# A change to a kernel

A Trainium2 kernel in raw Bass. Each change is traced through the code before it is run; then its result is given, and at the end why.

## The inputs

From the reference program:

~~~python
D_MODEL = 1024
BATCH = 1
SEQ = 512
DEPTH = 2
GRID_W = 64
CTX_LEN = 256
EPS = 1e-6
POOL_WINDOWS = (2, 4, 8, 16)
POOL_GROUPS = len(POOL_WINDOWS)
POOL_GROUP_DIM = D_MODEL // 8
POOL_WIDTH = POOL_GROUPS * POOL_GROUP_DIM
SGU_HEADS = 4
SGU_HEAD_DIM = D_MODEL // 8
SGU_WIDTH = SGU_HEADS * SGU_HEAD_DIM
CHUNK = 128
AB_IN = 2 * POOL_WIDTH + 3 * SGU_WIDTH
AB_MIX = POOL_WIDTH + SGU_WIDTH
FNET_HEADS = 4
FNET_HEAD_DIM = D_MODEL // 8
FNET_WIDTH = FNET_HEADS * FNET_HEAD_DIM
MLA_HEADS = 8
QK_NOPE = 64
QK_ROPE = 32
V_DIM = 64
Q_LORA = D_MODEL // 4
KV_LORA = D_MODEL // 8
MLA_WIDTH = MLA_HEADS * V_DIM
CD_IN = 2 * FNET_WIDTH + Q_LORA + KV_LORA + QK_ROPE + MLA_WIDTH
CD_MIX = FNET_WIDTH + MLA_WIDTH
ROPE_AXIS = QK_ROPE // 2
ROPE_BASE = 10000.0
Q_BLOCK = 128
ALPHA = (2 * DEPTH) ** 0.25
BETA = (8 * DEPTH) ** -0.25
N_EVEN = (DEPTH + 1) // 2
N_ODD = DEPTH // 2
CHUNK_2 = 64
HEAD_DIM = 64
N_HEADS_TOTAL = D_MODEL // HEAD_DIM
N_HEADS_B = N_HEADS_TOTAL // 4
def setup_inputs(seed=0):
    out = dict(first_inputs(seed))
    for name, value in second_inputs(seed + 1).items():
        if name != "x":
            out[name + "_2"] = value
    return out
def setup_inputs(seed=0):
    import zlib
    import numpy as np
    out = dict(_drawn_inputs(seed))
    spreads = {}
    factors = {'ctx': 8.0,
     'c_ctx': 5.279,
     'ab_b_mod': 8.0,
     'ab_pool_scale': 8.0,
     'ab_sgu_b': 8.0,
     'cd_b_mod': 8.0,
     'cd_q_norm': 8.0,
     'cd_kv_norm': 8.0,
     'cd_w_q_up': 6.632,
     'diff_lambda_k1_2': 8.0,
     'rel_bias_2': 2.681}
    for name, (base, spread) in spreads.items():
        noise = np.random.default_rng([zlib.crc32(name.encode()), seed]).standard_normal(out[name].shape)
        drawn = base * np.exp(spread * noise) if base else spread * noise
        out[name] = __import__('jax').numpy.asarray(drawn.astype(out[name].dtype))
    for name, factor in factors.items():
        out[name] = (out[name] * factor).astype(out[name].dtype)
    return out
~~~

## The kernel

This version passes the check below. Parts that the changes do not touch are left out, as marked.

~~~python
from contextlib import ExitStack
import math
import numpy as np
import concourse.bass as bass
from concourse import mybir
F32 = mybir.dt.float32
F32R = mybir.dt.float32r
ACT = mybir.ActivationFunctionType
ALU = mybir.AluOpType
AX = mybir.AxisListType
P = 128
D = 1024
KT = D // P
L = 512
LC = 256
LA = L + LC
NT = L // P
NC = LC // P
BANK = 512
# ... lines 20 to 52 left out
STARTS = {0: 0, 1: 512, 3: 896, 2: 1024}
SW = 1280
# ... lines 55 to 75 left out
    def __init__(self, sem, step=1):
        self.sem, self.step, self.count, self.values = sem, step, 0, {}
    def mark(self, event):
        self.count += self.step
        self.values[event] = self.count
        return self.sem, self.step
# ... lines 82 to 90 left out
class Ring:
    def __init__(self, slots):
        self.slots, self.at = list(slots), 0
    def take(self):
        self.at += 1
        return self.slots[(self.at - 1) % len(self.slots)]
    def take_pair(self):
        if self.at % 2:
# ... lines 99 to 102 left out
def weight_plan():
# ... lines 104 to 111 left out
    for ch, (c0, n) in enumerate(CD_CHUNKS):
# ... lines 113 to 117 left out
    for layer in range(DEPTH):
        for f in (1, 2):
            if f == 2:
                for c, (_, pieces) in enumerate(MIX_CHUNKS):
                    add(("mix_in", layer, c), "w_in_2", layer, "pieces", pieces, CW, True)
                for c in range(4):
                    add((("mix", layer), c), "w_out_2", layer, "rows", 256 * c, 2, True)
# ... lines 125 to 130 left out
def mix_streams():
    bands = [(h, t) for p in (0, 1) for t in range(NT) for h in (2 * p, 2 * p + 1)] + [(h, t) for t in range(NT) for h in (4, 5)]
    diffs = [(h, t) for p in (0, 1) for t in range(NT) for h in (2 * p, 2 * p + 1)]
    streams = {}
    for letter, name, items in (("a", "band_scores", bands), ("b", "band_turn", bands), ("c", "band_values", bands), ("d", "diff_scores", diffs),
                                ("e", "diff_weights", diffs), ("f", "diff_turn", diffs), ("g", "diff_values", diffs)):
        streams[letter] = [(name, i, *item) for i, item in enumerate(items)]
# ... lines 138 to 144 stand in the diff
    for c in range(2, len(MIX_CHUNKS)):
        dense.append(("chunk", c))
        if MIX_CHUNKS[c][0][0] == "V":
            dense += [("project_v", c, t, piece) for t in range(NT) for piece in range(2)]
            streams["k"] += [("keep_v", c, t) for t in range(NT)]
        else:
            dense += [("project", c, part, piece) for part in range(2) for piece in range(4)]
            streams["k"] += [("keep", c, part) for part in range(2)]
# ... lines 153 to 155 left out
    for letter, name, n in (("m", "assemble_norm", NT), ("l", "assemble_gain", NT), ("y", "out_end", NT), ("q", "square", NT - 1), ("r", "turn", NT - 1)):
        streams[letter] = [(name, t) for t in range(n)]
    streams["n"], streams["o"] = ([("assemble_turn", t, part) for t in range(NT)] for part in range(2))
    streams["v"] = [("widen",)]
    return streams
MIX_ENGINES = {"chunk": "pe", "project": "pe", "project_v": "pe", "keep": "act", "keep_v": "act", "projected": "pe", "out": "pe", "out_end": "act dve pool", "widen": "pe",
# ... lines 162 to 178 stand in the diff
    order = [next(at[letter]) for letter in MIX_LETTERS[engine]]
    assert all(next(rest, None) is None for rest in at.values())
    return order
# ... lines 182 to 186 left out
def build(nc, A, out):
    ctx = ExitStack()
    names = [0]
    def sb(scope, name, shape, dt=F32):
        names[0] += 1
        return scope.enter_context(nc.sbuf_tensor(f"{name}_{names[0]}", shape, dt))
    with ctx:
        signals = []
        def signal(name, step=1):
            signals.append(Signal(ctx.enter_context(nc.semaphore(name)), step))
            return signals[-1]
# ... lines 198 to 207 left out
        band_landed, stick_landed = signal("band_bias_landed", 16), signal("stick_consts_landed", 16)
        lam_landed, dist_landed = signal("lambda_consts_landed", 16), signal("distances_landed", 16)
        stored = signal("stored", 16)
        psum_full = signal("psum_full")
# ... lines 212 to 225 left out
        scale_made, part_made, h_lo_made = signal("one_plus_scale_made"), signal("scaled_by_dve"), signal("h_lo_made")
        sgu_w_turned, diag_made, v_stats = signal("sgu_w_turned"), signal("gate_diag_made"), signal("v_stats_made")
        v_normed, u_gated_made, mixed = signal("v_normed"), signal("u_gated_made"), signal("mixed")
# ... lines 229 to 235 stand in the diff
        biased_in, ob_step = signal("scores_biased"), signal("subln_step")
        pool_biased = signal("mean_biased_by_pool")
        consts_set, zeroed, pooled = signal("consts_set"), signal("pool_in_zeroed"), signal("pooled")
        rsqrt_made, ln_made, masked, stick_cut = (signal(n) for n in ("rsqrt_made", "ln_made", "band_masked", "stick_masked"))
        bank_of, freed = {}, {}
        psum = ctx.enter_context(nc.psum_tensor("psum", [P, 8 * BANK], F32))
        def bank(b, n=BANK, off=0):
            return psum[:, b * BANK + off:b * BANK + off + n]
        def full(event, n=BANK, off=0):
            return bank(bank_of.get(event, 0), n, off)
        def rows(event, p0, p1, n=BANK, off=0):
# ... lines 247 to 249 left out
        plain_scope = ExitStack()
        w_plain = [[sb(plain_scope, "w_plain", [P, 2048]) for _ in range(2)][1] for _ in range(2)]
        plain_scope.close()
        w_split = [(sb(ctx, "w_hi", [P, 2048], F32R), sb(ctx, "w_lo", [P, 2048], F32R)) for _ in range(2)]
        X = sb(ctx, "X", [P, NT, D])
        probs_scope = ExitStack()
        sb(probs_scope, "first_blocks", [P, 4, L])
        probs = [sb(probs_scope, "probs", [P, LA]) for _ in range(2)]
        probs_scope.close()
        plain_scope = ExitStack()
        main_plain = [sb(plain_scope, "h_plain", [P, KT, L]) for _ in range(2)][1]
        plain_scope.close()
        main_hi = sb(ctx, "h_hi", [P, KT, L], F32R)
# ... lines 263 to 268 stand in the diff
        work_rounded = [sb(rounded_scope, "work_rounded", [P, BANK], F32R) for _ in range(2)]
        rounded_scope.close()
        work = [sb(ctx, "work", [P, BANK]) for _ in range(3)]
        stats = sb(ctx, "stats", [P, 32])
        vec_scope = ExitStack()
        vec_rows = sb(vec_scope, "vec_rows", [NVEC, P])
        vec_scope.close()
        ctx_parts = ExitStack()
        ctx_hi, ctx_lo = sb(ctx_parts, "ctx_hi", [P, KT, LC], F32R), sb(ctx_parts, "ctx_lo", [P, KT, LC], F32R)
        ctx_parts.close()
        keys_scope = ExitStack()
        kT = [sb(keys_scope, "kT", [P, LA]) for _ in range(4)]
        q_rope = sb(keys_scope, "q_rope", [P, 2, L])
        keys_scope.close()
        wide = [sb(ctx, "wide", [P, D]) for _ in range(2)]
        post_g, pre_g = sb(ctx, "post_g", [P, D]), sb(ctx, "pre_g", [P, D])
        first = ExitStack()
# ... lines 286 to 293 left out
        ctx_scope, ab = ExitStack(), ExitStack()
        CTX = sb(ctx_scope, "CTX", [P, NC, D])
        mod_scope = ExitStack()
        mod_w = [sb(mod_scope, "mod_w", [P, KT, CW]) for _ in range(8)]
        mod_scope.close()
        pooled_in = sb(ab, "pool_in", [P, 4, HALO * 3 + LA])
        silu_ga = sb(ab, "silu_ga", [P, 4, LA])
        sums_scope = ExitStack()
        late_sums = sb(sums_scope, "late_mod_w", [P, KT, CW])
        sums_scope.close()
# ... lines 304 to 313 left out
        ab.close()
        ab_tail = ExitStack()
        ab_spare = [(sb(ab_tail, "spare_hi", [P, 2048], F32R), sb(ab_tail, "spare_lo", [P, 2048], F32R)) for _ in range(2)]
        ab_g, ab_b = sb(ab_tail, "g_row", [P, D]), sb(ab_tail, "b_row", [P, D])
        ab_tail.close()
        ctx_scope.close()
        cd = ExitStack()
# ... lines 321 to 331 left out
        fourier = ExitStack()
# ... lines 333 to 337 left out
        fourier.close()
        mla = ExitStack()
# ... lines 340 to 343 left out
        mla.close()
        cd.close()
        cd_tail = ExitStack()
        cd_g, cd_b = sb(cd_tail, "g_row", [P, D]), sb(cd_tail, "b_row", [P, D])
        cd_spare = [(sb(cd_tail, "spare_hi", [P, 2048], F32R), sb(cd_tail, "spare_lo", [P, 2048], F32R)) for _ in range(2)]
        cd_tail.close()
        first.close()
        plain_scope = ExitStack()
        hi_plain, ff_plain = (sb(plain_scope, n, [P, FT, L]) for n in ("ff_room", "ff_plain"))
        plain_scope.close()
        ffn_scope = ExitStack()
        ff_hi = sb(ffn_scope, "ff_hi", [P, FT, L], F32R)
        ff_lo = sb(ffn_scope, "ff_lo", [P, FT, L], F32R)
        ffn_scope.close()
# ... lines 358 to 371 stand in the diff
        sub_g = sb(mix, "subln_g", [P, 64])
        band_bias = sb(mix, "band_bias", [P, 6, 256])
        o_tok = sb(mix, "o_tok", [P, NT, 640])
        stats_mix = sb(mix, "stats_mix", [P, 216])
        mix.close()
        dist, map1 = post_g[:, 0:L], [post_g[:, L:D], pre_g[:, 0:L]]
        v_c_room = v_c[:, :, :].rearrange("p t n -> p (t n)")
        late_slots, squares = [v_c_room[:, 0:L], v_c_room[:, L:D]], v_c_room[:, D:D + 256]
# ... lines 380 to 385 stand in the diff
        for i in range(3):
            feature[i * P] = (q_a[:, i, :], 0.125)
            feature[384 + i * P] = (k_a[:, i, :], 1.0)
            feature[1920 + i * P] = (q_c[:, i, :], 0.125)
# ... lines 390 to 406 left out
        def fast_weights(key, name):
# ... lines 408 to 410 left out
            elif key[0] == "gate":
                parts = [t[:, (n - 4 + 3 * lo) * L:(n - 3 + 3 * lo) * L] for t, lo in ((fast_room, 0), (fast_room, 1), (fast_room_plain, 1))]
# ... lines 413 to 433 left out
        for key, c in CHUNK.items():
            if PLAN[c][5]:
                spare = key[1] - (FT // 2 if key[0][0] == "ffn" else 4) + 2 if key[0] in ("ab_out", "cd") or key[0][0] in ("mix", "ffn") else -1
# ... lines 437 to 440 left out
        def weights(key):
            nk, n = shape_of(CHUNK[key])
            return [t[:, 0:nk * n].rearrange("p (k n) -> p k n", k=nk) for t in split_tiles(key)]
        def split_tiles(key):
# ... lines 445 to 451 left out
            if key[0][0] == "mix":
# ... lines 453 to 502 left out
        def sync_program(sp):
# ... lines 504 to 590 left out
            for i in range(4):
                if i == 2:
                    raws_to(CHUNK["cd_in", 0] + 6)
                at = rows_of(i)
                for k in range(2):
                    sp.dma_start(q_turn[:, k, :, ROPE_AT[i], :], q_heads[k][:, i::4, NOPE:QK]).then_inc(*mla_landed.mark("q_rope"))
                sp.dma_start(rope_c[at, :], A["k_rope_cos"][NOPE:QK, :]).then_inc(*mla_landed.mark("rope"))
                sp.dma_start(rope_s[at, :], A["k_rope_sin"][NOPE:QK, :]).then_inc(*mla_landed.mark("rope"))
                sp.dma_start(swap[at, at], A["k_rope_swap"][NOPE:QK, NOPE:QK]).then_inc(*mla_landed.mark("rope"))
# ... lines 600 to 620 left out
            for layer in range(DEPTH):
                for s in (("ffn", 1, layer), ("mix", layer), ("ffn", 2, layer)):
# ... lines 623 to 627 left out
                    if s[0] == "mix":
# ... lines 629 to 632 left out
                        sp.dma_start(strict[:, :, :], A["k_strict"].rearrange("s p n -> p s n")).then_inc(*stick_landed.mark(layer))
                        sp.dma_start(tri[:, :], A["k_tri"]).then_inc(*stick_landed.mark(layer))
# ... lines 635 to 649 left out
        def tensor_program(pe):
# ... lines 651 to 660 left out
            def mm(o, lhsT, rhs, start, stop):
                return pe.matmul(o, lhsT, rhs, start=start, stop=stop, skip_group_check=True)
# ... lines 663 to 1097 left out
            def ffn(f, layer, before, more):
# ... lines 1099 to 1108 left out
                for q, key in enumerate(fast_keys(f, layer)):
                    banks = {}
                    for product, name, to in FAST_ORDER:
# ... lines 1112 to 1116 left out
                        elif product == 6:
                            pe.wait_ge(*w_lo_made[key, "S2"])
                            if q == 0:
                                pe.wait_ge(*fast_t["lo", s])
# ... lines 1121 to 1139 left out
            def mixing(layer, before):
                s = ("mix", layer)
                proj, soft, stick = Ring([0, 1]), Ring([2, 3, 4]), Ring([5, 6, 7])
# ... lines 1143 to 1161 left out
                for step in MIX_ORDER["pe"]:
# ... lines 1163 to 1168 left out
                    elif kind == "project":
# ... lines 1170 to 1172 left out
                        for k in range(2 * piece, 2 * piece + 2):
                            m = mm3(bank(b), w[0][:, k, j * P:(j + 1) * P], w[1][:, k, j * P:(j + 1) * P], h_hi[0][:, k, :], h_lo[0][:, k, :],
# ... lines 1175 to 1177 left out
                    elif kind == "project_v":
                        _, c, t, piece = step
                        event, w = ("value", s, c, t), weights(chunk[0])
                        b = bank_of[event] if piece else claim(proj.take(), event)
                        for k in range(4 * piece, 4 * piece + 4):
                            m = mm3(bank(b, CW), tokens(h_hi, k, t * P, P), tokens(h_lo, k, t * P, P), w[0][:, k, :], w[1][:, k, :], k == 0,
# ... lines 1184 to 1188 left out
                    elif kind == "band_pair":
                        _, i, h, t = step
                        width = (t + 1) * P
                        pair = [claim(soft.take(), ("as", s, i + odd)) for odd in range(2)]
                        if t == 0:
                            pe.wait_ge(*mix_kept[s, 384 + P * (h // 2)])
                        for odd, b in enumerate(pair):
                            p0 = 64 * odd
                            done(mm(bank(b, width), q_a[p0:p0 + 64, h // 2, t * P:(t + 1) * P], k_a[p0:p0 + 64, h // 2, 0:width], True, True),
                                 ("as", s, i + odd))
                    elif kind == "band_turn":
                        _, i, h, t = step
                        pe.wait_ge(*exp_made["a", s, i])
                        turn_probs(("at", s, i), band_slot(i), t)
                    elif kind == "band_values":
                        _, i, h, t = step
                        b = claim(soft.take(), ("av", s, i))
# ... lines 1206 to 1209 left out
                    elif kind == "diff_scores":
                        _, i, h, t = step
                        width = (t + 1) * P
                        for mp in range(2):
                            p0, blk = 32 * ((2 * h + mp) % 4), (2 * h + mp) // 4
                            b = claim(soft.take(), ("bs", s, i, mp))
                            if h % 2 == t == mp == 0:
                                pe.wait_ge(*mix_kept[s, 1408 + P * blk])
                            done(mm(bank(b, width), q_b[p0:p0 + 32, blk, t * P:(t + 1) * P], k_b[p0:p0 + 32, blk, 0:width], True, True), ("bs", s, i, mp))
# ... lines 1219 to 1222 left out
                    elif kind == "diff_values":
                        _, i, h, t = step
                        b = claim(soft.take(), ("bv", s, i))
# ... lines 1226 to 1229 left out
                    elif kind == "stick_part":
                        _, h, part = step
                        tiles, o = (((0,), 0), ((1, 3), 512), ((2,), 1024))[part]
                        pair = [claim(stick.take(), ("cs", s, h + odd, part)) for odd in range(2)]
                        if part == 0:
                            pe.wait_ge(*mix_kept[s, 2304 + P * (h // 2)])
                        for kt in tiles:
                            for odd, b in enumerate(pair):
                                p0 = 64 * odd
                                m = mm(bank(b, L - kt * P, STARTS[kt] - o), k_c[p0:p0 + 64, h // 2, kt * P:(kt + 1) * P],
                                       q_c[p0:p0 + 64, h // 2, kt * P:L], True, True)
                                if kt == tiles[-1]:
# ... lines 1242 to 1255 stand in the diff
                        pair = [claim(stick.take(), ("cv", s, h + odd)) for odd in range(2)]
                        pe.wait_ge(*mix_kept[s, "v", 1 if h < 2 else 2, NT - 1])
                        pe.wait_ge(*stick_step["weights", s, h])
                        pe.wait_ge(*stick_step["weights", s, h + 1])
                        for kt in range(NT):
                            for odd, b in enumerate(pair):
                                p0 = 64 * odd
                                m = mm(psum[p0:p0 + 64, b * BANK + kt * P:(b + 1) * BANK], v_c[:, kt, (h + odd) * 64:(h + odd + 1) * 64],
                                       stick_ring[odd][1][:, STARTS[kt]:STARTS[kt] + L - kt * P], kt == 0, kt == 3)
                                if kt == 3:
                                    done(m, ("cv", s, h + odd))
                    elif kind == "widen":
                        soft.slots = soft.slots + stick.slots
                    elif kind == "assemble_turn":
                        _, t, part = step
                        k0, k1 = ((0, 3), (3, 5))[part]
                        b = claim(soft.take(), ("ot", s, t, part))
                        if part == 0:
# ... lines 1274 to 1276 left out
                        for k in range(k0, k1):
                            m = pe.transpose(bank(b, P, (k - k0) * P), o_tok[:, t, k * P:(k + 1) * P], ident[:, :])
                        done(m, ("ot", s, t, part))
                    elif kind == "out":
                        _, t, c, h = step
                        if c == h == 0:
                            soft.slots, soft.at = ([2, 3, 4, 5, 6, 7], [4, 5, 6, 7], [6, 7], [0, 1])[t], 0
# ... lines 1284 to 1294 left out
                rot.at = 0
            before = "cd"
            for layer in range(DEPTH):
                ffn(1, layer, before, True)
                mixing(layer, ("ffn", 1, layer))
                ffn(2, layer, ("mix", layer), layer + 1 < DEPTH)
                before = ("ffn", 2, layer)
        def scalar_program(act):
            def spare_free(key):
# ... lines 1304 to 1309 left out
                elif s[0] == "mix":
# ... lines 1311 to 1313 left out
            def split_hi(key):
# ... lines 1315 to 1321 left out
                act.activation(split_tiles(key)[0][:, 0:nk * n], raw[c % 2][:, 0:nk * n], ACT.Copy).then_inc(*w_hi_made.mark(key))
# ... lines 1323 to 1325 left out
            def split_piece(c, i):
# ... lines 1327 to 1330 left out
                at = slice(i * BANK, (i + 1) * BANK)
                act.activation(split_tiles(key)[0][:, at], raw[CHUNK[key] % 2][:, at], ACT.Copy).then_inc(*w_hi_made.mark((key, i)))
# ... lines 1333 to 1347 left out
            def turn(kind, t, hi, off, scale, shift):
# ... lines 1349 to 1358 left out
                act.activation(tokens(hi, slice(0, 4), off, P), wv, ACT.Copy).then_inc(*h_hi_made.mark(event))
# ... lines 1360 to 1362 left out
                act.activation(tokens(hi, slice(4, 8), off, P), wv, ACT.Copy).then_inc(*h_hi_made.mark(event))
            def split_hi_of(event, o, src, ready):
                act.wait_ge(*ready)
                act.activation(o, src, ACT.Copy).then_inc(*h_hi_made.mark(event))
# ... lines 1367 to 1378 left out
            def turn_hi(s, t):
                for h in range(2):
                    event = ("rt", s, t, h)
                    act.wait_ge(*psum_full[event])
                    act.activation(main_hi[:, 4 * h:4 * h + 4, t * P:(t + 1) * P], full(event).rearrange("p (k n) -> p k n", k=4),
                                   ACT.Copy).then_inc(*h_hi_made.mark(event))
# ... lines 1385 to 1417 left out
            def features(p):
# ... lines 1419 to 1426 left out
                act.activation(main_hi[:, k, :], w[:, :], ACT.Copy).then_inc(*h_hi_made.mark(event))
                event = ("xs", p, 1)
                act.wait_ge(*part_made["sum", event])
                act.activation(main_hi[:, k + 1, :], work_tile(event)[:, :], ACT.Copy).then_inc(*h_hi_made.mark(event))
# ... lines 1431 to 1522 left out
            for hd in range(4):
# ... lines 1524 to 1527 left out
                if hd == 1:
                    act.wait_ge(*rope_step["rope", "kr"])
                    for i in range(4):
                        at = rows_of(i)
                        act.activation(kT[i][at, :], krT[at, :], ACT.Copy).then_inc(*keys_shared.mark(i))
# ... lines 1533 to 1601 left out
            def ffn(f, layer, before, more):
# ... lines 1603 to 1613 left out
                def hi_blocks(key, name):
# ... lines 1615 to 1621 left out
                    act.activation(dst, src, ACT.Copy).then_inc(*w_hi_made.mark((key, name)))
                def hi_mixed(key, name):
                    act.wait_ge(*(fast_first if name in ("S1", "S2") else fast_mixed)[key, name])
                    dst, _, src = fast_weights(key, name)
                    act.activation(dst, src, ACT.Copy).then_inc(*w_hi_made.mark((key, name)))
                def keep(q, product, to, name):
                    act.wait_ge(*psum_full["fast", s, q, product])
                    b = bank_of.get(("fast", s, q, to), 0)
                    act.activation(fast_stage(q, name), bank(b, quarter), ACT.Copy).then_inc(*fast_kept.mark((s, q, name)))
                def ff_rounded(c):
                    act.wait_ge(*psum_full["fast", s, len(keys) - 1, 7 if c < 3 else 4])
                    act.wait_ge(*(fast_summed[s, 2 * (c - FAST_FROM) + 1, "end"] if c >= FAST_FROM else gated["up", s, 2 * c + 1, int(c == 0)]))
                    act.activation(ff_hi[:, 2 * c:2 * c + 2, :], ff_plain[:, 2 * c:2 * c + 2, :], ACT.Copy).then_inc(*ff_hi_made.mark(("ff", s, c)))
# ... lines 1635 to 1641 left out
                for i in range(4):
                    act.activation(t_hi[:, i, :, :], t_plain[:, i, :, :], ACT.Copy).then_inc(*fast_rounded.mark((s, i)))
# ... lines 1644 to 1683 left out
            def mixing(layer, before):
                s = ("mix", layer)
# ... lines 1686 to 1691 left out
                for step in MIX_ORDER["act"]:
# ... lines 1693 to 1713 left out
                    elif kind == "band_turn":
                        _, i, h, t = step
                        event = ("at", s, i)
# ... lines 1717 to 1736 left out
                    elif kind == "stick_scores":
# ... lines 1738 to 1740 left out
                        for part, (o, n) in enumerate(((0, 512), (512, 512), (1024, 256))):
                            for odd in range(2):
                                event = ("cs", s, h + odd, part)
                                copy(stick_ring[odd][1][:, o:o + n], event, full(event, n), stick_copied, (s, h + odd, part))
                    elif kind == "stick_log":
                        h = step[1]
                        soft = stick_ring[h % 2][0]
                        act.wait_ge(*stick_dve["abs", s, h])
# ... lines 1749 to 1754 stand in the diff
                        act.wait_ge(*stick_dve["sums", s, h, 3])
                        act.activation(z[:, :], z[:, :], ACT.Exp).then_inc(*stick_step.mark(("weights", s, h)))
                    elif kind == "stick_values":
                        h = step[1]
# ... lines 1759 to 1761 left out
                    elif kind == "stick_split":
# ... lines 1763 to 1767 left out
                        act.activation(main_hi[:, 5 + i, :], q_c[:, i, :], ACT.Copy).then_inc(*h_hi_made.mark(("stick", s, i)))
                    elif kind == "assemble_turn":
                        _, t, part = step
                        k0, k1 = ((0, 3), (3, 5))[part]
                        event, n = ("ot", s, t, part), k1 - k0
# ... lines 1773 to 1778 left out
                    elif kind == "out_end":
                        if step[1] == 0:
                            act.preload_act_table(ACT.Silu)
                            for i in (LATE_BAND - 2, LATE_BAND - 1):
                                act.wait_ge(*psum_full["at", s, i])
# ... lines 1784 to 1790 left out
            for layer in range(DEPTH):
                ffn(1, layer, "cd" if layer == 0 else ("ffn", 2, layer - 1), True)
                mixing(layer, ("ffn", 1, layer))
                ffn(2, layer, ("mix", layer), layer + 1 < DEPTH)
        def vector_program(dve):
            def split_lo(key):
                c = CHUNK[key]
                nk, n = shape_of(c)
                hi, lo = split_tiles(key)
                dve.wait_ge(*w_hi_made[key])
                dve.tensor_tensor(lo[:, 0:nk * n], raw[c % 2][:, 0:nk * n], hi[:, 0:nk * n].bitcast(F32),
                                  ALU.subtract).then_inc(*w_lo_made.mark(key))
# ... lines 1803 to 1805 left out
            def split_piece(c, i):
                key = ("cd", c)
                hi, lo = split_tiles(key)
                at = slice(i * BANK, (i + 1) * BANK)
                dve.wait_ge(*w_hi_made[key, i])
                dve.tensor_tensor(lo[:, at], raw[CHUNK[key] % 2][:, at], hi[:, at].bitcast(F32),
                                  ALU.subtract).then_inc(*w_lo_made.mark(key if i == 3 else (key, i)))
            def split_lo_of(event, o, src, hi):
                dve.wait_ge(*h_hi_made[event])
                dve.tensor_tensor(o, src, hi.bitcast(F32), ALU.subtract).then_inc(*h_lo_made.mark(event))
# ... lines 1816 to 1821 left out
            def mod_turn(n):
# ... lines 1823 to 1833 left out
                dve.tensor_tensor(out_, out_, col(name, 2 * ch, 2).unsqueeze(2).broadcast_to([P, 2, 2]), ALU.add).then_inc(*mod_made.mark(n))
# ... lines 1835 to 1899 left out
            def turn_lo(s, t):
                for h in range(2):
                    event = ("rt", s, t, h)
                    ks, at = slice(4 * h, 4 * h + 4), slice(t * P, (t + 1) * P)
# ... lines 1904 to 2016 left out
            def mid_product(event):
# ... lines 2018 to 2027 left out
                dve.tensor_tensor(w.rearrange("p (q i) -> p q i", i=P), full(event, n).rearrange("p (q i) -> p q i", i=P),
                                  sgu_b[:, g, :].unsqueeze(1).broadcast_to([P, n // P, P]), ALU.add).then_inc(*part_made.mark(("biased", event)))
# ... lines 2030 to 2103 left out
            for ch in range(8):
# ... lines 2105 to 2117 left out
                elif ch == 5:
                    for t in range(6):
# ... lines 2120 to 2122 left out
                        dve.tensor_copy(w[:, P:2 * P].rearrange("p (g c) -> p g c", g=4),
                                        full(event, 32, P).unsqueeze(1).broadcast_to([P, 4, 32])).then_inc(*kept_dve.mark(event))
# ... lines 2125 to 2162 left out
            def pair_ropes(p):
                if p > 1:
                    dve.wait_ge(*psum_full["scores", 2 * p - 3, NT - 1, 0])
                for hd in (2 * p, 2 * p + 1):
                    at = rows_of(hd)
                    dve.tensor_copy(qT[hd % 4][at, :], q_rope[at, hd // 4, :]).then_inc(*q_turned.mark(hd))
# ... lines 2169 to 2237 left out
            def ffn(f, layer, before, more):
# ... lines 2239 to 2248 left out
                def mix_tokens():
# ... lines 2250 to 2258 left out
                    dve.tensor_tensor(t3, t3, t1, ALU.subtract).then_inc(*fast_t.mark(("T3", s)))
# ... lines 2260 to 2264 left out
                    dve.tensor_tensor(t4, b21, t2, ALU.subtract).then_inc(*fast_t.mark(("mixed", s)))
                def lo_blocks(key, name):
                    dve.wait_ge(*w_hi_made[key, name])
                    if name == "A1":
                        dst, hi = [w_split[slot_of[key]][j][:, 0:2 * L].rearrange("p (k n) -> p k n", k=KT) for j in (1, 0)]
                        src = raw[CHUNK[key] % 2][:, :].rearrange("p (k n) -> p k n", k=KT)[:, :, 0:P]
                    else:
                        hi, dst, _ = fast_weights(key, "A22")
                        src = fast_block(key, 1, 1)
                    dve.tensor_tensor(dst, src, hi.bitcast(F32), ALU.subtract).then_inc(*w_lo_made.mark((key, name)))
                def lo_mixed(key, name):
# ... lines 2276 to 2278 left out
                    hi, lo, plain = fast_weights(key, name)
                    dve.tensor_tensor(lo, plain, hi.bitcast(F32), ALU.subtract).then_inc(*w_lo_made.mark(key if name == "S4" else (key, name)))
                def first_mixed(key):
# ... lines 2282 to 2286 left out
                    dve.tensor_tensor(s2, s1, fast_block(key, 0, 0), ALU.subtract).then_inc(*fast_first.mark((key, "S2")))
# ... lines 2288 to 2324 left out
                def ff_rest(c):
                    dve.wait_ge(*ff_hi_made["ff", s, c])
                    at = slice(2 * c, 2 * c + 2)
                    dve.tensor_tensor(ff_lo[:, at, :], ff_plain[:, at, :], ff_hi[:, at, :].bitcast(F32), ALU.subtract).then_inc(*ff_lo_made.mark(("ff", s, c)))
# ... lines 2329 to 2335 left out
                m.then_inc(*fast_t.mark(("lo", s)))
# ... lines 2337 to 2365 left out
            def mixing(layer, before):
# ... lines 2367 to 2375 left out
                def minus_lambda():
                    dve.wait_ge(*lam_exp[s])
                    dve.tensor_tensor(lam_s[:, 4:5], lam_s[:, 2:3], lam_s[:, 3:4], ALU.subtract).then_inc(*lam_made.mark(("difference", s)))
# ... lines 2379 to 2381 left out
                for step in MIX_ORDER["dve"]:
# ... lines 2383 to 2391 left out
                    elif kind == "band_scores":
# ... lines 2393 to 2398 left out
                        if i > 1:
                            dve.wait_ge(*psum_full["at", s, i - 2])
# ... lines 2401 to 2455 left out
                    elif kind == "stick_abs":
                        h = step[1]
                        soft, z = stick_ring[h % 2]
                        dve.wait_ge(*stick_copied[s, h, 2])
                        dve.scalar_tensor_tensor(out=soft[:, :], in0=z[:, :], scalar=-1.0, in1=z[:, :], op0=ALU.mult,
                                                 op1=ALU.min).then_inc(*stick_dve.mark(("abs", s, h)))
                    elif kind == "stick_mask":
                        h = step[1]
                        soft, z = stick_ring[h % 2]
# ... lines 2465 to 2476 stand in the diff
                    elif kind == "assemble_norm":
                        t = step[1]
                        ob = o_tok[:, t, 384:640]
# ... lines 2480 to 2491 left out
                    elif kind == "assemble_turn":
                        _, t, part = step
                        k0, k1 = ((0, 3), (3, 5))[part]
                        event, n, at = ("ot", s, t, part), k1 - k0, slice(t * P, (t + 1) * P)
                        split_lo_of(event, main_lo[:, k0:k1, at], full(event, n * P).rearrange("p (k n) -> p k n", k=n), main_hi[:, k0:k1, at])
                        freed[event] = h_lo_made[event]
                    elif kind == "assemble_gain":
# ... lines 2499 to 2501 left out
                        dve.tensor_tensor(ov, ov, stat("ob", t, 4, 8).unsqueeze(2).broadcast_to([P, 4, 64]), ALU.mult).then_inc(*ob_step.mark(("normed", s, t)))
                        dve.wait_ge(*ob_step["normed", s, t])
                        dve.tensor_tensor(ov, ov, sub_g[:, :].unsqueeze(1).broadcast_to([P, 4, 64]), ALU.mult).then_inc(*ob_step.mark(("done", s, t)))
# ... lines 2505 to 2516 left out
            for layer in range(DEPTH):
                ffn(1, layer, "cd" if layer == 0 else ("ffn", 2, layer - 1), True)
                mixing(layer, ("ffn", 1, layer))
                ffn(2, layer, ("mix", layer), layer + 1 < DEPTH)
        def gpsimd_program(pool):
# ... lines 2522 to 2524 left out
            pool.memset(ones[:, :], 1.0).then_inc(*consts_set.mark("ones"))
# ... lines 2526 to 2531 left out
            for g, window in enumerate(POOL_WINDOWS):
# ... lines 2533 to 2543 left out
                for r, (off, n) in enumerate(RANGES):
# ... lines 2545 to 2547 left out
                    pool.tensor_tensor(a, src[:, o:o + n], a, ALU.subtract).then_inc(*pooled.mark(g))
# ... lines 2549 to 2581 left out
            for layer in range(DEPTH):
                for s in (("ffn", 1, layer), ("mix", layer), ("ffn", 2, layer)):
                    before = {"mix": ("ffn", 1, layer)}.get(s[0])
                    if s[0] == "ffn":
                        before = ("mix", layer) if s[1] == 2 else ("cd" if layer == 0 else ("ffn", 2, layer - 1))
                    mean_rsqrt(("turn", before, 3), "turn", 3)
                    if s[0] == "ffn":
                        for q, key in enumerate(fast_keys(s[1], layer)):
# ... lines 2590 to 2596 left out
                            pool.tensor_tensor(mixed_["S3"], fast_block(key, 0, 0), fast_block(key, 0, 1), ALU.subtract).then_inc(*fast_mixed.mark((key, "S3")))
                            pool.wait_ge(*fast_first[key, "S2"])
                            pool.tensor_tensor(mixed_["S4"], fast_block(key, 1, 0), mixed_["S2"], ALU.subtract).then_inc(*fast_mixed.mark((key, "S4")))
                    if s[0] == "mix":
                        pool.wait_ge(*band_landed[layer])
                        pool.memset(band_bias[0:64, :, 192:256], NEG).then_inc(*masked.mark(s))
                        for step in MIX_ORDER["pool"]:
                            if step[0] == "stick_mask":
                                h = step[1]
                                soft, z = stick_ring[h % 2]
# ... lines 2607 to 2616 stand in the diff
                            elif step[0] == "out_end":
                                mean_rsqrt(("y", s, step[1]), "rms", step[1])
                            elif step[0] == "square":
                                mean_rsqrt(("turn", s, step[1]), "turn", step[1])
# ... lines 2621 to 2636 left out
def shape_constants():
# ... lines 2638 to 2647 left out
    cos, sin = np.ones((QK, L)), np.zeros((QK, L))
# ... lines 2649 to 2689 left out
~~~

## The check

Each version is built for the chip and then run in the instruction-level simulator with its race detector on. The run must end, and the outputs must be finite and agree with the reference within bounds. A version can fail by a data race, a semaphore race, a deadlock, NaN or inf, wrong values, a read of memory that it has not written, or a refusal by the build. The simulator fills memory that was never written with NaN and refuses most reads of bytes that still belong to an earlier tile.

## Change 1, to the kernel above

~~~diff
--- before.py
+++ after.py
@@ -138,7 +138,7 @@
     streams["a"] = [step for i in range(0, len(bands), 2) for step in [("band_pair", *streams["a"][i][1:]), *streams["a"][i:i + 2]]]
     for letter, heads in (("s", (0, 2, 4)), ("t", (1, 3, 5))):
         streams[letter] = [step for h in heads for step in
-                           ([("stick_part", h, part) for part in range(3)] + [("stick_scores", h)]) * (letter == "s") + [("stick_abs", h), ("stick_log", h), ("stick_mask", h)] +
+                           ([("stick_part", h, part) for part in range(3)] + [("stick_scores", h)]) * (letter == "s") + [("stick_abs", h), ("stick_log", h), ("stick_mask", h), ("stick_round", h)] +
                            [("stick_sums", h, kt) for kt in range(NT)] + [("stick_exp", h)] + [("stick_value_pair", h)] * (letter == "s") +
                            [("stick_values", h)]]
     dense, streams["k"] = [], []
@@ -162,17 +162,17 @@
                "split": "act dve", "split_out": "act dve", "stick_split": "act dve", "split_next": "act dve",
                "band_pair": "pe", "band_scores": "act dve", "band_turn": "pe act", "band_values": "pe dve",
                "diff_scores": "pe act dve", "diff_weights": "dve", "diff_turn": "pe act", "diff_values": "pe act",
-               "stick_part": "pe", "stick_scores": "act", "stick_abs": "dve", "stick_log": "act", "stick_mask": "dve pool", "stick_sums": "pe dve",
+               "stick_part": "pe", "stick_scores": "act", "stick_abs": "dve", "stick_log": "act", "stick_mask": "dve pool", "stick_round": "act dve", "stick_sums": "pe dve",
                "stick_exp": "act", "stick_value_pair": "pe", "stick_values": "act", "assemble_norm": "dve pool", "assemble_gain": "dve", "assemble_turn": "pe act dve",
                "square": "act dve pool", "turn": "pe act dve"}
 MIX_LETTERS = {
-    "pe": ("vppspspsaapbpbppppappbbppppcpcappppppppppcbcppcppttbppssbpdtpptppdfppadpssppsppcpppbpspspsfbpccpppabppppcppdpbafbdpppppc"
-           "ssgttgttpffgdpcsspdpppcsdfspspspbbppgappppfdggfdppdfpfdgpgpppfcdggppfdgcstbfdbggastfdccttssfabbsccabbgnfgccbbpcpaogcppnp"
+    "pe": ("vppspspsaapbpbppppappbbppppcpcappppppppppcbcppcppssbppssbpdppppdfttppadpttppsppcpppbpspspsfbpccpppabppppcppdpbafbdpppppc"
+           "ssgssgpffgdpttcttpdpppcsdfspspspbbppgappppfdggfdppdfpfdgpgpppfcdggppfdgcssbfdbssggafdccttttfabbsccabbgnfgccbbpcpaogcppnp"
            "pppppnbobppppppccooprpppnpppppppprppppr"),
-    "act": ("wsaakkatkkabbwkswkkaabbkbwkaakbkbddktfwsskkwkatsbadfksbkktwkkababdkdbgwfaktggffdksawkstsddtsbbfgkkfdgdgfwddggakfffaxgggf"
-           "ddkwbfggxbfaaddtsbbfaastbbxngaafbgbwownyagaonbbqyoonqyrwqryr"),
-    "dve": ("aawtasaaawsccwtcacctwastsdtetddsswacewatssaatecccwdeadasscettttwdscsdcewdtseetaasddeeddewecddcseetdaatsdttcesscwaaeccaan"
-           "xmxxlcccowwncmaalomymlnlcqcooynqrywqryr"),
+    "act": ("wsaakkatkkabbwkswkkaabbkbswkaakbkbdtdksfwtskkwkatsbadfksbkktwskkababdkdbgwfaktgsgffdktawkstsddtsbbfgkkfdgdgfswddggakfffa"
+           "xgggfddkwbfggxbtfaaddstbbfaastbbxngaafbgbwownyagaonbbqyoonqyrwqryr"),
+    "dve": ("aawtasaaawsccwtcaccswssassdtedttdttwacewatssaatecccswdeadasscssetwdttcttdcewdtseetaasddeesddewecddcsseedsstaadcttttecwaa"
+           "eccaanxmxxlcccowwncmaalomymlnlcqcooynqrywqryr"),
     "pool": "stststmmymmqyqyqy",}
 def mix_order(engine):
     at = {letter: iter([step for step in steps if engine in MIX_ENGINES[step[0]].split()]) for letter, steps in mix_streams().items()}
@@ -229,7 +229,7 @@
         biased, residual, kept_dve = signal("variance_biased"), signal("residual_step"), signal("latent_kept_by_dve")
         rope_step, maxed, turned_dve = signal("rope_step"), signal("row_max_made"), signal("probs_turned_by_dve")
         summed, gated, ff_lo_made = signal("reciprocal_made"), signal("up_gated"), signal("ff_lo_made")
-        stick_dve = signal("stick_step_dve")
+        stick_dve, stick_hi, ones_made = signal("stick_step_dve"), signal("softplus_rounded"), signal("ones_rounded")
         fast_rounded, fast_first = signal("fast_tokens_rounded"), signal("fast_first_mixed")
         fast_summed, fast_kept, fast_mixed, fast_t = signal("fast_summed"), signal("fast_product_kept"), signal("fast_weights_mixed"), signal("fast_tokens_mixed")
         attn_put, lam_made, weighed = signal("attention_put"), signal("lambda_made"), signal("maps_weighed")
@@ -263,6 +263,9 @@
         main_lo = sb(ctx, "h_lo", [P, KT, L], F32R)
         cols = sb(ctx, "cols", [P, NVEC])
         ident = sb(ctx, "ident", [P, P])
+        rounded_scope = ExitStack()
+        ones_rounded = sb(rounded_scope, "ones_rounded", [P, P], F32R)
+        rounded_scope.close()
         ones = sb(ctx, "ones", [P, P])
         half = sb(ctx, "minus_half", [P, 8])
         rounded_scope = ExitStack()
@@ -358,14 +361,22 @@
         mix, mix_tail = ExitStack(), ExitStack()
         mix_spare = [(sb(mix_tail, "spare_hi", [P, 2048], F32R), sb(mix_tail, "spare_lo", [P, 2048], F32R)) for _ in range(2)]
         mix_tail.close()
+        rounded_scope = ExitStack()
+        soft_lo = [[sb(rounded_scope, "softplus_lo", [P, SW], F32R) for _ in range(2)][0] for _ in range(2)]
+        q_c_rounded, k_c_rounded = (sb(rounded_scope, n, [P, 3, L], F32R) for n in ("q_c_rounded", "k_c_rounded"))
+        rounded_scope.close()
         stick_ring = [(sb(mix, "softplus", [P, SW]), sb(mix, "log_weights", [P, SW])) for _ in range(2)]
         q_c, k_c = (sb(mix, n, [P, 3, L]) for n in ("q_c", "k_c"))
+        soft_last = sb(mix, "softplus_last", [P, 2 * P], F32R)
         q_a, k_a = (sb(mix, n, [P, 3, L]) for n in ("q_a", "k_a"))
         q_b, k_b = (sb(mix, n, [P, 2, L]) for n in ("q_b", "k_b"))
         v_a, v_c = (sb(mix, n, [P, NT, 384]) for n in ("v_a", "v_c"))
         v_b = sb(mix, "v_b", [P, NT, 256])
         far = sb(mix, "far_bias", [P, 6])
         strict = sb(mix, "strict", [P, 2, P])
+        rounded_scope = ExitStack()
+        tri_rounded = sb(rounded_scope, "tri_rounded", [P, P], F32R)
+        rounded_scope.close()
         tri = sb(mix, "suffix_tri", [P, P])
         lam = sb(mix, "lambda", [P, 4, 32])
         lam_s = sb(mix, "lambda_stats", [P, 8])
@@ -380,6 +391,11 @@
         a_slots = [wide[0][:, 0:L], wide[0][:, L:D]]
         map0 = [wide[1][:, 0:L], wide[1][:, L:D]]
         turned = {"a": [work[0], work[1]], "b": [work[2], pre_g[:, L:D]]}
+        def diagonals(tile, kts):
+            step = STARTS[kts[1]] - STARTS[kts[0]]
+            return tile[:, STARTS[kts[0]]:STARTS[kts[0]] + 2 * step].rearrange("p (a n) -> p a n", a=2)[:, :, 0:P]
+        def soft_hi(h, part):
+            return (q_c_rounded[:, h // 2, :], k_c_rounded[:, h // 2, :], soft_last[:, :])[part]
         def band_slot(i):
             return late_slots[i % 2] if i >= LATE_BAND else a_slots[i % 2]
         feature = {}
@@ -1242,14 +1258,15 @@
                                     done(m, ("cs", s, h + odd, part))
                     elif kind == "stick_sums":
                         _, h, kt = step
-                        soft_ = stick_ring[h % 2][0]
                         b = claim(stick.take(), ("csum", s, h, kt))
                         if kt == 0:
-                            pe.wait_ge(*stick_cut[s, h])
-                            pe.wait_ge(*stick_landed[layer])
-                        m = mm(bank(b, L - kt * P), tri[:, :], soft_[:, STARTS[kt]:STARTS[kt] + L - kt * P], True, kt == 3)
-                        for k2 in range(kt + 1, NT):
-                            m = mm(bank(b, L - k2 * P, (k2 - kt) * P), ones[:, :], soft_[:, STARTS[k2]:STARTS[k2] + L - k2 * P], False, k2 == 3)
+                            pe.wait_ge(*stick_dve["lo", s, h])
+                            pe.wait_ge(*ones_made["tri", s])
+                        for k2 in range(kt, NT):
+                            o, n = STARTS[k2], L - k2 * P
+                            hi = soft_hi(h, o // L)[:, o % L:o % L + n]
+                            for high, part in ((True, hi), (False, soft_lo[h % 2][:, o:o + n])):
+                                m = mm(bank(b, n, (k2 - kt) * P), (tri_rounded if k2 == kt else ones_rounded)[:, :], part, k2 == kt and high, False)
                         done(m, ("csum", s, h, kt))
                     elif kind == "stick_value_pair":
                         h = step[1]
@@ -1749,6 +1766,13 @@
                         act.activation(soft[:, :], soft[:, :], ACT.Exp).then_inc(*stick_step.mark(("exp", s, h)))
                         act.wait_ge(*stick_step["exp", s, h])
                         act.activation(soft[:, :], soft[:, :], ACT.Ln, bias=1.0).then_inc(*stick_step.mark(("log", s, h)))
+                    elif kind == "stick_round":
+                        h = step[1]
+                        act.wait_ge(*stick_cut["soft", s, h])
+                        if h:
+                            act.wait_ge(*psum_full["csum", s, h - 1, NT - 1])
+                        for part, n in enumerate((L, L, 2 * P)):
+                            act.activation(soft_hi(h, part), stick_ring[h % 2][0][:, part * L:part * L + n], ACT.Copy).then_inc(*stick_hi.mark((s, h, part)))
                     elif kind == "stick_exp":
                         h = step[1]
                         z = stick_ring[h % 2][1]
@@ -2465,12 +2489,23 @@
                         dve.wait_ge(*stick_step["log", s, h])
                         dve.scalar_tensor_tensor(out=soft[:, :], in0=z[:, :], scalar=0.0, in1=soft[:, :], op0=ALU.max,
                                                  op1=ALU.add).then_inc(*stick_dve.mark(("softplus", s, h)))
+                    elif kind == "stick_round":
+                        h = step[1]
+                        if h == 0:
+                            dve.wait_ge(*stick_landed[layer])
+                            dve.tensor_copy(ones_rounded[:, :], ones[:, :])
+                            dve.tensor_copy(tri_rounded[:, :], tri[:, :]).then_inc(*ones_made.mark(("tri", s)))
+                        for part, n in enumerate((L, L, 2 * P)):
+                            at = slice(part * L, part * L + n)
+                            dve.wait_ge(*stick_hi[s, h, part])
+                            m = dve.tensor_tensor(soft_lo[h % 2][:, at], stick_ring[h % 2][0][:, at], soft_hi(h, part).bitcast(F32), ALU.subtract)
+                        m.then_inc(*stick_dve.mark(("lo", s, h)))
                     elif kind == "stick_sums":
                         _, h, kt = step
                         z = stick_ring[h % 2][1]
                         event, width, o = ("csum", s, h, kt), L - kt * P, STARTS[kt]
                         if kt == 0:
-                            dve.wait_ge(*stick_cut[s, h])
+                            dve.wait_ge(*stick_cut["weights", s, h])
                         dve.wait_ge(*psum_full[event])
                         dve.tensor_tensor(z[:, o:o + width], z[:, o:o + width], full(event, width), ALU.subtract).then_inc(*stick_dve.mark(("sums", s, h, kt)))
                         freed[event] = stick_dve["sums", s, h, kt]
@@ -2607,10 +2642,11 @@
                                 if h == 0:
                                     pool.wait_ge(*stick_landed[layer])
                                 pool.wait_ge(*stick_dve["softplus", s, h])
-                                for kt in range(NT):
-                                    o = STARTS[kt]
-                                    pool.tensor_tensor(soft[:, o:o + P], soft[:, o:o + P], strict[:, 0, :], ALU.mult)
-                                    pool.tensor_tensor(z[:, o:o + P], z[:, o:o + P], strict[:, 1, :], ALU.add).then_inc(*stick_cut.mark((s, h)))
+                                for tile, mask, op, event in ((soft, 0, ALU.mult, "soft"), (z, 1, ALU.add, "weights")):
+                                    for kts in ((0, 1), (3, 2)):
+                                        d = diagonals(tile, kts)
+                                        pool.tensor_tensor(d, d, strict[:, mask, :].unsqueeze(1).broadcast_to([P, 2, P]), op).then_inc(
+                                            *stick_cut.mark((event, s, h)))
                             elif step[0] == "assemble_norm":
                                 t = step[1]
                                 rsqrt(("ob", s, t), stat("ob", t, 4, 8), stat("ob", t, 0, 4), 4)
~~~

### Trace

1. The hunks, in order.
- `mix_streams`: adds `("stick_round", h)` after `stick_mask` in streams s and t.
- `MIX_ENGINES`, `MIX_LETTERS`: `stick_round` goes to act and dve, and the pe, act and dve strings are rewritten.
- Signals: `stick_hi` and `ones_made`.
- `ones_rounded`: an F32R overlay of `ones`.
- Mix scope: overlays `soft_lo`, `q_c_rounded`, `k_c_rounded`, `tri_rounded`, and a new buffer `soft_last` of 256 columns.
- Helpers `diagonals` and `soft_hi`.
- PE `stick_sums`: F32R hi and lo products, with new waits.
- ACT `stick_round`: three rounded copies.
- DVE `stick_round`: constants and lo parts. The DVE sums wait becomes `stick_cut["weights", ...]`.
- Pool mask: four instructions on two-diagonal views, with split events.

2. Overlay addresses. `[[sb(...) for _ in range(2)][0] for _ in range(2)]` allocates four SW tiles and keeps numbers 0 and 2. `stick_ring` then allocates softplus, log_weights, softplus, log_weights. So `soft_lo[0]` lies on softplus 0 and `soft_lo[1]` on softplus 1. `q_c_rounded` and `k_c_rounded` begin after 4 × 1280 columns, exactly where `q_c` and `k_c` begin. `ones_rounded` and `tri_rounded` sit on `ones` and `tri`. The overlays match.

3. Space. Floats in mix: 5120 + 3072 + 256 + 3072 + 2048 + 3072 + 1024 + 6 + 256 + 128 + 128 + 8 + 64 + 1536 + 2560 + 216 = 22566, or 90264 bytes. Printed permanent buffers, in bytes: `w_split` 32768, X 16384, `main_hi` and `main_lo` 32768, `ident` and `ones` 1024, `half` 32, work 6144, stats 128, wide 8192, `post_g` and `pre_g` 8192, which is 105632. `cols` is at most 512, since `vec_rows` puts NVEC on partitions. `raw` is in a left-out line; two tiles of 2048 columns would be 16384. That gives 212792 against about 208 KiB. It fits, by little, if nothing else permanent is hidden. The sum is not fully formed, so some doubt stays.

4. Does `mix_spare` still cover only finished data? Its four 2048-column tiles are 8192 columns: the ring (5120) plus `q_c` and `k_c` (3072). `soft_last` starts at 8192, outside. The last rounded reads, `csum` of head 5, precede the last value pair, so the new use does not outlive the old one. The left-out `spare_free` lines are unchanged.

5. Indices. `soft_hi(h, o // L)[:, o % L:...]`: k2=0 gives part 0, 0:512; k2=1 gives part 1, 0:384; k2=3 (o=896) gives part 1, 384:512; k2=2 (o=1024) gives part 2, 0:256. The copies of 512, 512 and 256 columns cover SW = 1280. `diagonals(tile, (0, 1))` has step 512 and picks columns 0 and 512; `(3, 2)` has step 128 and picks 896 and 1024. These are the four old diagonals. The Pool operands are all SBUF, with a step-0 broadcast input, and later dims step along the partition. All indices agree.

6. Does rounding destroy `q_c` or `k_c` before their scores are made? PE reads row h//2 in `stick_part` for both heads of a pair. ACT `stick_scores` consumes `("cs", s, h + odd, part)` for all three parts and both heads before that pair's `stick_log`. The rounded write follows on ACT, after `stick_cut["soft", s, h]`. The other rows are untouched. Closed by the `cs` copies.

7. Heads 0 and 1 share a hi row, and all heads share `soft_last`. Round 1 waits `psum_full["csum", s, 0, 3]`. The Trainium skill's TensorE page says matmuls complete in program order, so every `csum` of head 0 has been read by then. That `csum` itself waited `stick_dve["lo", s, 0]`, so DVE's read of hi is finished too. For h=2 the guard is head 1, and for h=5 head 4. In layer 1, h=0 has no such wait, but its `stick_cut` descends from layer 0's sums through `stick_log`, scores and ACT order. The write is ordered.

8. In-place lo. DVE waits `stick_hi[s, h, part]`, then writes lo over that part of softplus. ACT has read that part by then. Pool's masking is ordered before ACT's read. Input and output addresses coincide element for element, and `tensor_tensor` has no 2-port mode, so halves cannot overtake one another. The increment sits on the last of three DVE instructions, and the skill describes DVE as strict FIFO. `stick_abs` for h+2 follows all four sums of h on DVE, and each sum waited its `psum_full`. Closed.

9. The constants. DVE waits `stick_landed[layer]`, copies `ones` in place, then `tri`, and marks `ones_made`. Ones, and a triangular constant of presumably small integers, survive rounding. Could PE be reading `ones` during the copy? The printed mixing code no longer does; earlier phases are behind results DVE has consumed; layer 0's `csum` reads precede layer 1. Left-out lines could hold another reader, and none is printed. Each rounded name is written through its own F32R handle before PE reads it.

10. Accumulation. For kt=0 the start flag is set only on the hi product at k2=0, n=512. The lo product adds. k2=1 adds hi and lo at offset 128, n=384, and so on to k2=3 at 384, n=128. For kt=3, one hi and one lo product of 128 columns. Offset plus width is always L − kt·P, inside the first write. stop is never set; the PSUM page says `last_mm` has no observable effect, and `mm` passes `skip_group_check=True`. Hi plus lo keeps nearly the fp32 value.

11. The Pool events. Soft is marked twice, then weights twice, each value kept at its last. ACT waits soft; DVE sums wait weights before touching z. ACT's Exp waits the fourth sum. Neither DVE's sums nor ACT's Exp reads z unmasked.

12. Order strings. ACT, s and t only: scores0, log1, log0, round0, round1, exp0, exp1, values0, values1, scores2, log2, log3, round2, round3, exp2, exp3, and likewise for 4 and 5 (15 s, 12 t as needed). DVE: abs1, abs0, mask0, mask1, round0, sums0 ×4, round1, sums1 ×4, and so on, 21 of each. PE keeps its letter totals and now runs head 0's sums (`ssbppssb`) before head 1's (`tt...tt`); pairs 2/3 and 4/5 likewise.

13. Cycles. Round 1 needs csum(0,3). PE issues that before its first `d`, and DVE sums0 free banks 5–7 without needing ACT's round 1. DVE's `e` for diff item 0 follows round 1. PE's `f` follows that `e`, and `tt` comes after `f`, matching DVE's later `tt`. For heads 4/5, PE runs `ccttttf`, while DVE takes one `c` before its `tttt`; the unread `c` holds bank 2, and the sums use banks 5 to 7. DVE mask5 before mask4 meets Pool's mask4 first, and ACT's logs do not wait on Pool. No cycle appears in these segments; the keep/project interleave depends partly on left-out lines.

14. Forecast. No fault follows from the printed lines. What remains is the narrow SBUF margin, unseen interleaving and unseen readers of `ones`. The riskiest new access is ACT's overwrite of a hi row shared by two heads, closed by `act.wait_ge(*psum_full["csum", s, h - 1, NT - 1])`. A pass is expected.

Verdict before the run: it passes the check (chance of passing: 82 in 100).

### Result

The version read memory that it had not written, or went out of bounds.

~~~text
RuntimeError: Attempt to read data for sbuf tensor ones_22 (id: 27) accessed memory that's potentially conflicting with
  - ones_rounded_21 (line 192, 
~~~

## Trying a fix

The message refuses a read through `ones_22` of bytes held by `ones_rounded_21`; its text is cut after "line 192," which is the allocation in `sb`. `ones_rounded` is an overlay of `ones`. In layer 0, DVE runs `dve.tensor_copy(ones_rounded[:, :], ones[:, :])`, and its write gives the bytes to `ones_rounded`. `ones` is set by the Pool's memset at the start, and no printed line sets it again. The branch `if h == 0:` comes once in each of the two layers, so layer 1 reads `ones` again and is refused. This added copy sets it off. The repair can stop that second read. The rounded constant persists, so copying only in layer 0 suffices without new space. The `tri` copy differs: SP loads `tri` anew in each layer. Softplus, `q_c` and `k_c` are likewise rewritten by their plain names before layer 1 reads them, the last two likely in left-out lines.

~~~diff
--- before.py
+++ after.py
@@ -2494,5 +2494,6 @@
                         if h == 0:
                             dve.wait_ge(*stick_landed[layer])
-                            dve.tensor_copy(ones_rounded[:, :], ones[:, :])
+                            if layer == 0:
+                                dve.tensor_copy(ones_rounded[:, :], ones[:, :])
                             dve.tensor_copy(tri_rounded[:, :], tri[:, :]).then_inc(*ones_made.mark(("tri", s)))
                         for part, n in enumerate((L, L, 2 * P)):
~~~

Layer 1 no longer reads `ones`; PE uses the `ones_rounded` bytes left by layer 0, while `ones_made` is still marked once per layer behind the fresh `tri` copy. No buffer, count or wait changes. The main risk is a left-out reader of `ones` after layer 0's copy, which would meet the same refusal. Accuracy or a race in layer 1 could also have been hidden. Neither is visible in the printed lines, so a pass is likelier than not. Chance of passing: 77 in 100.

The patched version passed the check.

The run confirms that without the layer 1 copy the check no longer refuses a read; no unseen reader of `ones` stopped it (it was not run on a chip). The patch cures the fault and gives up no order or space. The remark on `q_c` and `k_c` being rewritten rests partly on left-out lines. Another place to mend is the allocation, where `ones_rounded` could get bytes of its own, but step 3 leaves little room for them.

## Why change 1 failed

The rule comes from the check: most reads of bytes that belong to another tile are refused, and a write through an overlaid name passes the bytes to it. For those reads, a plain name is readable again only once it has been written again.

Before the change no second name lay on `ones`, and PE read the memset's values directly in both layers.

A chip would probably not be harmed (not run): the refused read finds the very values that the passing version multiplies by in layer 1, and at most rounds them again.

The trace in hindsight. Step 9 stopped short. It said "Each rounded name is written through its own F32R handle before PE reads it" and "layer 0's `csum` reads precede layer 1". That tests the order of accesses and the ownership of the rounded name only. It left untested whether the plain name could still be read after its bytes had changed hands.

Following the DVE step into layer 1 would have shown it: `if h == 0:` has no condition on the layer, `mixing` sits in `for layer in range(DEPTH)`, and the printed fill of `ones` is the one memset. The contrast was printed too, since `tri` gets a DMA beside `stick_landed.mark(layer)`.

Step 2 closed with "The overlays match" without following ownership over time. Step 14's "No fault follows from the printed lines" is false: layer 1's read of `ones` is printed. The step ranked the shared hi row as riskiest; its doubt about "unseen readers of `ones`" passed over the printed reader. Recounting the space sum in step 3 finds no error.

To carry over. When a repeated step writes a tile's bytes through a second name, trace the second trip: most later reads through the first name need a write through the first name before them. Where the written values persist, making the copy once is enough if nothing reads the first name afterwards.
